# A change to a kernel

A Trainium2 kernel in raw Bass. Each change is traced through the code before it is run; then its result is given, and at the end why.

## The inputs

From the reference program:

~~~python
D_MODEL = 1024
BATCH = 1
SEQ = 512
DEPTH = 2
CHUNK = 64
D_MIX = D_MODEL
CONV_CH = D_MIX // 4
CONV_WIDTH = 31
HEAD_DIM = 64
N_Q_HEADS = (D_MIX // 2) // HEAD_DIM
N_KV_HEADS = 2
Q_PER_KV = N_Q_HEADS // N_KV_HEADS
ATTN_WIDTH = N_Q_HEADS * HEAD_DIM
KV_WIDTH = N_KV_HEADS * HEAD_DIM
WINDOW = 128
WINDOW_CHUNKS = WINDOW // CHUNK
ROPE_THETA = 500000.0
ROPE_DIM = HEAD_DIM // 4
GMLP_WIDTH = D_MIX // 4
GMLP_HEADS = 4
GMLP_HEAD_DIM = GMLP_WIDTH // GMLP_HEADS
GMLP_BLOCK = 128
OFF_CONV = 0
OFF_Q = OFF_CONV + 2 * CONV_CH
OFF_K = OFF_Q + ATTN_WIDTH
OFF_V = OFF_K + KV_WIDTH
OFF_GMLP = OFF_V + KV_WIDTH
D_IN = OFF_GMLP + 2 * GMLP_WIDTH
N_EXPERTS = 16
N_GROUPS = 4
EXPERTS_PER_GROUP = N_EXPERTS // N_GROUPS
TOP_K = 2
D_EXPERT = D_MODEL // 2
LN_EPS = 1e-5
DN_ALPHA = (2 * DEPTH) ** 0.25
DN_BETA = (8 * DEPTH) ** -0.25
kernel_name = 'hybrid_conv_swa_gmlp_moe_block'
_drawn_inputs = setup_inputs
def setup_inputs(seed: int = 0) -> dict:
    key = jax.random.key(seed)
    ks = jax.random.split(key, 24)
    f32 = jnp.float32
    def nrm(k, shape, scale):
        return jax.random.normal(k, shape, f32) * scale
    return {
        'x': nrm(ks[0], (BATCH, SEQ, D_MODEL), 1.0),
        'w_in': nrm(ks[1], (DEPTH, D_MODEL, D_IN), D_MODEL ** -0.5),
        'b_in': nrm(ks[2], (DEPTH, D_IN), 0.02),
        'conv_w': nrm(ks[3], (DEPTH, CONV_WIDTH, CONV_CH), CONV_WIDTH ** -0.5),
        'conv_b': nrm(ks[4], (DEPTH, CONV_CH), 0.02),
        'conv_ln_g': 1.0 + nrm(ks[5], (DEPTH, CONV_CH), 0.02),
        'conv_ln_b': nrm(ks[6], (DEPTH, CONV_CH), 0.02),
        'attn_sinks': nrm(ks[7], (DEPTH, N_Q_HEADS), 0.5),
        'gmlp_ln_g': 1.0 + nrm(ks[8], (DEPTH, GMLP_WIDTH), 0.02),
        'gmlp_ln_b': nrm(ks[9], (DEPTH, GMLP_WIDTH), 0.02),
        'gmlp_w_s': nrm(ks[10], (DEPTH, GMLP_HEADS, GMLP_BLOCK, GMLP_BLOCK), GMLP_BLOCK ** -0.5),
        'gmlp_b_s': 1.0 + nrm(ks[11], (DEPTH, GMLP_HEADS, GMLP_BLOCK), 0.02),
        'w_out': nrm(ks[12], (DEPTH, D_MIX, D_MODEL), (D_MIX ** -0.5) * DN_BETA),
        'b_out': nrm(ks[13], (DEPTH, D_MODEL), 0.02),
        'ln_mix_g': 1.0 + nrm(ks[14], (DEPTH, D_MODEL), 0.02),
        'ln_mix_b': nrm(ks[15], (DEPTH, D_MODEL), 0.02),
        'w_router': nrm(ks[16], (D_MODEL, N_EXPERTS), D_MODEL ** -0.5),
        'router_bias': nrm(ks[17], (N_EXPERTS,), 0.01),
        'exp_w_gate': nrm(ks[18], (DEPTH, N_EXPERTS, D_MODEL, D_EXPERT), D_MODEL ** -0.5),
        'exp_w_up': nrm(ks[19], (DEPTH, N_EXPERTS, D_MODEL, D_EXPERT), D_MODEL ** -0.5),
        'exp_w_down': nrm(ks[20], (DEPTH, N_EXPERTS, D_EXPERT, D_MODEL), (D_EXPERT ** -0.5) * DN_BETA),
        'ln_ffn_g': 1.0 + nrm(ks[21], (DEPTH, D_MODEL), 0.02),
        'ln_ffn_b': nrm(ks[22], (DEPTH, D_MODEL), 0.02),
    }
def setup_inputs(seed=0):
    import zlib
    import numpy as np
    out = dict(_drawn_inputs(seed))
    spreads = {}
    factors = {'conv_b': 3.059,
     'conv_ln_g': 4.06,
     'conv_ln_b': 5.261,
     'attn_sinks': 29.626,
     'gmlp_ln_g': 5.831,
     'gmlp_ln_b': 7.469,
     'gmlp_b_s': 5.387}
    for name, (base, spread) in spreads.items():
        noise = np.random.default_rng([zlib.crc32(name.encode()), seed]).standard_normal(out[name].shape)
        drawn = base * np.exp(spread * noise) if base else spread * noise
        out[name] = __import__('jax').numpy.asarray(drawn.astype(out[name].dtype))
    for name, factor in factors.items():
        out[name] = (out[name] * factor).astype(out[name].dtype)
    return out
~~~

## The kernel

This version passes the check below. Parts that the changes do not touch are left out, as marked.

~~~python
from contextlib import ExitStack
import numpy as np
import concourse.bass as bass
from concourse import mybir
F32 = mybir.dt.float32
BF16 = mybir.dt.bfloat16
I32 = mybir.dt.int32
F32R = mybir.dt.float32r
ALU = mybir.AluOpType
ACT = mybir.ActivationFunctionType
AX = mybir.AxisListType
P = 128
D = 1024
KD = D // P
T = 512
TT = T // P
DEPTH = 2
# ... lines 18 to 30 left out
FE = D // 2
KF = FE // P
EPS = 1e-5
ALPHA = (2 * DEPTH) ** 0.25
# ... lines 35 to 38 left out
C_BIN, C_CW, C_CB, C_CG, C_CLB, C_SINK, C_RB = 0, 14, 76, 78, 80, 82, 90
# ... lines 40 to 52 left out
def build(nc, a):
    ctx = ExitStack()
    with ctx:
        def sem(name):
            return ctx.enter_context(nc.semaphore(name))
# ... lines 58 to 64 left out
        xtok = sb("xtok", [P, TT, D])
# ... lines 66 to 69 left out
        xg, ysb, sg = moemem[:, 0:1024], moemem[:, 1024:2048], moemem[:, 2048:2560]
# ... lines 71 to 78 left out
        ycomb = [slot[0][1][:, D * j:D * j + D] for j in range(TT)]
# ... lines 80 to 96 left out
        col = sb("col", [P, NCOL])
        wr = sg[:, 0:KD * E].rearrange("p (k e) -> p k e", k=KD)
        ident = cst[:, K_ID:K_ID + P]
        onesc = sb("onesc", [P, P])
        onesb = sb("onesb", [P, P], BF16)
        utri = sb("utri", [P, P], BF16)
        selb = sb("selb", [P, TT, E], BF16)
        small = sb("small", [P, 160])
        startf = sb("startf", [P, DEPTH, E + 1])
        starti = sb("starti", [P, DEPTH * (E + 1)], I32)
        toki = sb("toki", [P, MAXCH], I32)
        gatef = sb("gatef", [P, MAXCH])
        gather_idx = sb("gather_idx", [P, 1], I32)
        scatter_idx = sb("scatter_idx", [P, 1], I32)
        gate_cur = sb("gate_cur", [P, 1])
# ... lines 112 to 117 stand in the diff
        rstd = small[:, 32:36]
        cve, crs = small[:, 36:40], small[:, 40:44]
        last_tok = small[:, 44:45]
        last_hot = xTh[:, 2048:2560]
        y_parts = [x[:, 0:1024] for x in (xTh, xTl)]
        bnm = [small[:, 112 + 12 * j:124 + 12 * j] for j in range(TT)]
        smax, snmax, ses, ssum = ([small[:, 48 + 32 * b + 8 * i:56 + 32 * b + 8 * i] for b in range(2)]
                                  for i in range(4))
        lg, ex, sel, lose, key, oh1, oh2, kk = (
            scr[:, 64 * i:64 * i + 64].rearrange("p (j e) -> p j e", j=TT) for i in range(8))
        oh12 = scr[:, 320:448].rearrange("p (r n) -> p r n", r=2)
        pr = scr[:, 512:608].rearrange("p (g m) -> p g m", m=6)
        gsc, gkey, ing = (scr[:, 608 + 16 * i:624 + 16 * i].rearrange("p (j g) -> p j g", j=TT) for i in range(3))
        r4 = [scr[:, 656 + 4 * i:660 + 4 * i] for i in range(6)]
        beat = scr[:, 1920:2176].rearrange("p (g m) -> p g m", m=EG * EG)
# ... lines 133 to 152 left out
        bank = [ctx.enter_context(nc.psum_tensor(f"bank{i}", [P, 512], F32)) for i in range(8)]
        x1d = [nc.dram_tensor(f"x1_rows{l}", [T, D], F32, kind="Internal").ap() for l in range(DEPTH)]
        yd = [nc.dram_tensor(f"y_rows{l}", [T, D], F32, kind="Internal").ap() for l in range(DEPTH)]
        const_in, ones_set = sem("const_in"), sem("ones_set")
        col_in, mixc_in, row_in, gm_in = sem("col_in"), sem("mixc_in"), sem("row_in"), sem("gm_in")
        xT_in = [sem(f"xT_in{i}") for i in range(4)]
        xtok_in, wr_in = sem("xtok_in"), sem("wr_in")
        wraw_in = [sem(f"wraw_in{i}") for i in range(2)]
        rows_in = sem("rows_in")
        wexp_in = [[sem(f"{n}_in{r}") for n in ("gate", "up", "down")] for r in range(2)]
        dve_chain, pool_chain = sem("dve_chain"), sem("pool_chain")
        xT_high, xT_low = sem("xT_high"), sem("xT_low")
        head_in = [sem(f"head_in{i}") for i in range(4)]
        head_high, head_low, eps_set = sem("head_high"), sem("head_low"), sem("eps_set")
        piece_high, piece_low, last_low = sem("piece_high"), sem("piece_low"), sem("last_low")
        proj_done = sem("proj_done")
        proj_act, proj_dve = sem("proj_act"), sem("proj_dve")
        sig_set, glu_read, rot_done, rot_used = sem("sig_set"), sem("glu_read"), sem("rot_done"), sem("rot_used")
        odd_taps, odd_copied, conv_acc, mean_done, cen_set, sq_set, var_done, cvar_set, crs_set, diag_set, spread_done = (
            sem(n) for n in ("odd_taps", "odd_copied", "conv_acc", "mean_done", "cen_set", "sq_set", "var_done",
                             "cvar_set", "crs_set", "diag_set", "spread_done"))
        conv_norm, conv_raw, conv_high, conv_low = (
            sem(n) for n in ("conv_norm", "conv_raw", "conv_high", "conv_low"))
        v_turned, v_set, voff_in = sem("v_turned"), sem("v_set"), sem("voff_in")
        gv_turned, gvar_set, grstd_set, gvh_set, gvn_set, gm_done, gm_raw, gm_high, gm_low = (
            sem(n) for n in ("gv_turned", "gvar_set", "grstd_set", "gvh_set", "gvn_set", "gm_done",
                             "gm_raw", "gm_high", "gm_low"))
        ws_zeroed = sem("ws_zeroed")
        mask_set, s_done, s_max, p_done, pn_done, pt_done, pt_act, pt_dve, o_done, o_high, o_low = (
# ... lines 182 to 189 stand in the diff
            first_hot, first_done, first_set, start_set, lgT_done, lgT_set = (
            sem(n) for n in ("lg_done", "rt_sub", "rt_exp", "rt_sel", "rk_done", "rt_hot", "tab_done", "tab_set",
                             "rt_late", "late_done", "late_set", "first_hot", "first_done", "first_set", "start_set",
                             "lgT_done", "lgT_set"))
        idx_set, gathered, dst_set = sem("idx_set"), sem("gathered"), sem("dst_set")
        gather_sent, scatter_sent = sem("gather_sent"), sem("scatter_sent")
        cur_set, scattered = sem("cur_set"), sem("scattered")
        xg_turned, xgT_high, xgT_low = sem("xg_turned"), sem("xgT_high"), sem("xgT_low")
        half_high, half_low, half_low_pool, half_used = (
            sem(n) for n in ("half_high", "half_low", "half_low_pool", "half_used"))
        split_done = [sem(f"{n}_split") for n in ("gate", "up", "down")]
        he_first = sem("he_first")
        sg_set, he_set, he_turned, heT_high, heT_low, y_set = (
            sem(n) for n in ("sg_set", "he_set", "he_turned", "heT_high", "heT_low", "y_set"))
        y_in = [sem(f"y_in{i}") for i in range(TT)]
        row_set = [sem(f"row_set{j}") for j in range(TT)]
        y_filled, yl_set, last_set, y_added = sem("y_filled"), sem("yl_set"), sem("last_set"), sem("y_added")
        out_stored = sem("out_stored")
# ... lines 208 to 211 left out
            return first_chunk(eng, l - 1, E) if l > 0 else 0
        def chunk_loops(eng, l, body, ready=None):
            starts = [first_chunk(eng, l, e) for e in range(3)]
            if ready:
                ready()
            for r in range(2):
                with eng.Fori(starts[r], starts[r + 1]) as c:
                    body(c, 0, r)
            with eng.Fori(1, E // 2) as pair:
                starts = [first_chunk(eng, l, 2 * pair + r) for r in range(2)]
                for r in range(2):
                    if r == 1:
                        starts.append(first_chunk(eng, l, 2 * pair + 2))
                    with eng.Fori(starts[r], starts[r + 1]) as c:
                        body(c, pair, r)
# ... lines 227 to 233 stand in the diff
            return x[:, 512 * i:512 * i + 512].rearrange("p (k n) -> p k n", k=2)
        def halves(i):
            return i // 2, slice(2048 * (i % 2), 2048 * (i % 2) + 2048), i % SLOTS
        def halves_done(c, piece, back=0):
            return c * HALVES + (2 * (piece + 1) + SLOTS - HALVES * back)
        def lows_done(c, i):
            return c * (HALVES - 1) + (i + 1 if i < POOL_HALF else i)
        @block.sync
        def _(sp):
            def mix_params(l):
                sp.dma_start(mixc, a["mixc"]).then_inc(mixc_in, 16)
                sp.dma_start(rowm, a["rowm"][l].partition_broadcast(P)).then_inc(row_in, 16)
                ws = a["ws_t"][l].rearrange("h j i -> j h i")
                sp.dma_start(wsT[0:64, :, :], ws[0:64, :, :]).then_inc(gm_in, 16)
                sp.dma_start(wsT[64:P, :, 64:P], ws[64:P, :, 64:P]).then_inc(gm_in, 16)
# ... lines 249 to 275 left out
            for l in range(DEPTH):
                if l == 0:
# ... lines 278 to 283 left out
                    sp.sem_inc(wraw_in[0], 16)
# ... lines 285 to 316 left out
                sp.wait_ge(ln_out, TT * (l + 1))
# ... lines 318 to 330 left out
                if l + 1 == DEPTH:
                    load_choices(l)
            for j in range(TT):
                sp.wait_ge(row_set[j], DEPTH)
# ... lines 335 to 337 left out
        def _(pe):
# ... lines 339 to 342 left out
            def project(l):
                task = [0]
                def channels(q, m, part=None):
                    t = task[0]
                    c = slice(0, T) if part is None else slice(T // 2 * part, T // 2 * part + T // 2)
                    if t >= 4 and t - 2 in PROJ_ACT:
                        pe.wait_ge(proj_act, l * len(PROJ_ACT) + PROJ_ACT.index(t - 2) + 1)
                    elif t >= 4:
                        pe.wait_ge(proj_dve, l * len(PROJ_DVE) + PROJ_DVE.index(t - 2) + 1)
# ... lines 352 to 357 left out
                    if part != 0:
# ... lines 359 to 381 left out
                else:
# ... lines 383 to 385 left out
                    for part in range(2):
                        task[0] = 0
                        pe.wait_ge(tr_low, 2 * TT * q + 4 * (part + 1))
                        channels(0, 0, part)
                        channels(0, 1, part)
                        channels(1, 0, part)
                        if part == 0:
                            turn(q, 2)
                            turn(q, 3)
                        channels(1, 1, part)
# ... lines 396 to 419 left out
            def turn_values(l):
                if l == 0:
                    pe.wait_ge(const_in, 16)
                pe.wait_ge(proj_act, l * len(PROJ_ACT) + PROJ_ACT.index(9) + 1)
# ... lines 424 to 427 left out
            def turn_gates(l):
                pe.wait_ge(proj_act, l * len(PROJ_ACT) + PROJ_ACT.index(11) + 1)
# ... lines 430 to 512 left out
            def out_rows(l, n, j, lo, hi):
                for k in range(lo, hi):
# ... lines 515 to 517 left out
                    elif k % 4 == 0:
# ... lines 519 to 541 left out
            def turn(q, j):
                if q % 2:
                    pe.wait_ge(row_set[j], q // 2 + 1)
                else:
                    pe.wait_ge(ln_out, TT * (q // 2) + j + 1)
# ... lines 547 to 550 left out
            def logits_high(l, j):
                if j == 0:
                    pe.wait_ge(tr_low, 2 * (TT * 2 * l + 1))
                elif j == 1:
# ... lines 555 to 669 left out
            def add_choices(l, end):
# ... lines 671 to 674 left out
                def chosen(j, part):
                    if j == 0 and part == 0:
                        pe.wait_ge(last_set, l + 1)
                        pe.wait_ge(y_set, end + (l + 1))
                    if j == 0 and part == 1:
                        pe.wait_ge(yl_set, l + 1)
                    for h in range(2):
                        mm = pe.matmul(bank[2 * j + h][:, :], last_hot[:, P * j:P * j + P],
                                       y_parts[part][:, 512 * h:512 * h + 512], start=False, stop=(part == 1))
# ... lines 684 to 688 left out
                chosen(0, 1).then_inc(y_added, 1)
                whole(1, 1)
                chosen(1, 0)
                chosen(1, 1).then_inc(y_added, 1)
                for j in range(2, TT):
# ... lines 694 to 696 left out
                    chosen(j, 1).then_inc(y_added, 1)
            pe.sem_inc(half_used, SLOTS)
            for l in range(DEPTH):
# ... lines 700 to 720 left out
                logits_low(l, 1)
                for j in (2, 3):
                    logits_high(l, j)
                    logits_low(l, j)
                turn_scores(l)
                first = chunks_before(pe, l)
                route(l)
                pe.sem_inc(he_turned, 2)
                pe.wait_ge(tab_set, l + 1)
                for i in range(2):
                    turn_gathered(first, l, i)
                late_tables(l)
                with pe.Fori(first_chunk(pe, l, 0), first_chunk(pe, l, E)) as c:
                    chunk(l, c)
                end = first_chunk(pe, l, E)
# ... lines 736 to 741 stand in the diff
                act.wait_ge(proj_done, PROJ * l + t + 1)
                return bank[t if t < 4 else t % 2][:, :]
            def piece(l, q):
                n = PIECES * l + q
                act.wait_ge(wraw_in[n % 2], 16 * (n // 2 + 1))
                if q in PIECE_FREE:
                    act.wait_ge(proj_done, PROJ * l + PIECE_FREE[q])
                elif q == PIECES - 1:
                    act.wait_ge(op_quarter, l + 1)
                act.activation(wh[(n + l) % SLOTS][:, :], wraw[n % 2], ACT.Copy).then_inc(piece_high, 1)
            def project(l):
                if l == 0:
                    for i in range(4):
                        act.wait_ge(head_in[i], 16)
                        act.activation(head(wh[0], i), head(wraw[0], i), ACT.Copy).then_inc(head_high, 1)
                        act.wait_ge(xT_in[i], 16)
                        act.activation(xparts[0][:, 2 * i:2 * i + 2, :], xraw[:, 2 * i:2 * i + 2, :], ACT.Copy)\
                           .then_inc(xT_high, 1)
                    act.wait_ge(head_high, 4)
                    act.sem_inc(piece_high, 1)
# ... lines 762 to 765 left out
                for m in range(2):
# ... lines 767 to 769 left out
                    act.activation(u[:, m, :], src, ACT.Sigmoid, bias=bias(2 * m)).then_inc(sig_set, 1)
                    act.wait_ge(sig_set, 2 * l + m + 1)
                    act.sem_inc(proj_act, 1)
                piece(l, 3)
                for m in range(4):
# ... lines 775 to 777 left out
                    act.activation(qr[:, m, :], src, ACT.Identity, bias=bias(4 + m)).then_inc(proj_act, 1)
# ... lines 779 to 783 left out
                act.activation(kr, src, ACT.Identity, bias=bias(8)).then_inc(proj_act, 1)
                src = tile(l, 9)
                act.activation(vT, src, ACT.Identity, bias=bias(9)).then_inc(proj_act, 1)
# ... lines 787 to 803 left out
            def gated(l, t, out):
                src = tile(l, t)
                act.activation(out, src, ACT.Gelu_apprx_tanh, bias=bias(t)).then_inc(proj_act, 1)
            def odd_copy(l, m):
                act.wait_ge(odd_taps, 2 * l + m + 1)
                act.activation(cv[:, m, :], bank[7 - 4 * m][:, :], ACT.Copy).then_inc(odd_copied, 1)
            def conv_squares(l):
                for m in range(2):
                    act.wait_ge(cen_set, 2 * l + m + 1)
                    act.activation(tmp[:, T * m:T * m + T], cv[:, m, :], ACT.Square).then_inc(sq_set, 1)
            def conv_silu(l):
                for m in range(2):
                    act.wait_ge(conv_norm, 2 * l + m + 1)
                    act.activation(cv[:, m, :], cv[:, m, :], ACT.Silu, bias=col[:, C_CLB + m:C_CLB + m + 1],
                                   scale=col[:, C_CG + m:C_CG + m + 1]).then_inc(conv_raw, 1)
            def conv_split(l):
                act.wait_ge(proj_done, PROJ * (l + 1))
                for m in range(2):
                    act.wait_ge(conv_raw, 2 * l + m + 1)
                    act.activation(xparts[0][:, m, :], cv[:, m, :], ACT.Copy).then_inc(conv_high, 1)
            def gm_split(l, m):
                act.wait_ge(gm_raw, 2 * l + m + 1)
                act.activation(xparts[0][:, 6 + m, :], gmr[:, m, :], ACT.Copy).then_inc(gm_high, 1)
            def softmax(l, b):
# ... lines 828 to 831 left out
                act.activation(ses[b % 2], ses[b % 2], ACT.Exp)
                for h in range(NQ):
                    x = act.activation(Pm[b % 2][:, h, :], bank[4 + h // 4][:, P * (h % 4):P * (h % 4) + P],
                                       ACT.Exp, bias=snmax[b % 2][:, h:h + 1], scale=HD ** -0.5,
                                       accum_out=ssum[b % 2][:, h:h + 1])
                x.then_inc(p_done, 1)
            def copy_turned(l, b):
                n = TT * l + b
                act.wait_ge(pt_done, n + 1)
                if b > 0:
                    act.wait_ge(o_done, n)
                act.activation(PT[:, 0:4, :], bank[6][:, :].rearrange("p (h q) -> p h q", h=4), ACT.Copy)\
                   .then_inc(pt_act, 1)
            def heads_high(l, b):
                n = TT * l + b
# ... lines 847 to 852 stand in the diff
                    act.activation(xparts[0][:, 4 * i:4 * i + 4, P * j:P * j + P],
                                   turned(q, j, i)[:, :].rearrange("p (k t) -> p k t", k=4), ACT.Copy)\
                       .then_inc(tr_high, 1)
            def scaled(q, j):
                act.wait_ge(ln_rstd, TT * q + j + 1)
                act.wait_ge(ln_norm, TT * q + j + 1)
                act.activation(xtok[:, j, :], xtok[:, j, :], ACT.Copy, scale=rstd[:, j:j + 1]).then_inc(ln_scaled, 1)
            def hidden_high(c, l, i):
                act.wait_ge(he_turned, c * 2 + (2 * l + 1 + i))
                act.activation(heT[0][:, 2 * i:2 * i + 2, :],
                               bank[4 + 3 * i][:, 0:256].rearrange("p (k t) -> p k t", k=2), ACT.Copy)\
                   .then_inc(heT_high, 1)
            def result(c, l, back):
                act.wait_ge(half_used, halves_done(c, 2, back))
                act.wait_ge(cur_set, c + (l + 2 - back))
                act.activation(ysb[:, 0:512], bank[5][:, :], ACT.Copy, scale=gate_cur[:, :])
                act.activation(ysb[:, 512:1024], bank[6][:, :], ACT.Copy, scale=gate_cur[:, :]).then_inc(y_set, 1)
            def last_result(c, l):
                act.wait_ge(half_used, halves_done(c, 2, 1))
                act.wait_ge(cur_set, c + (l + 1))
                for n in range(2):
                    x = act.activation(y_parts[0][:, 512 * n:512 * n + 512], bank[5 + n][:, :], ACT.Copy, scale=gate_cur[:, :])
                x.then_inc(y_set, 1)
            def half_high_part(c, i, l, pair, r):
# ... lines 877 to 880 left out
                act.activation(wh[s][:, :], slot[r][p][:, cols], ACT.Copy).then_inc(half_high, 1)
            def gathered_high(c, l, i):
                act.wait_ge(xg_turned, c * 2 + (2 * l + 1 + i))
                act.activation(xgT[0][:, 4 * i:4 * i + 4, :], bank[2 + i][:, :].rearrange("p (k t) -> p k t", k=4),
                               ACT.Copy).then_inc(xgT_high, 1)
# ... lines 886 to 902 left out
            act.sem_inc(sg_set, 1)
            for l in range(DEPTH):
# ... lines 905 to 914 left out
                if l == 0:
                    act.wait_ge(wr_in, 16)
                    act.activation(wrp[0], wr[:, :, :], ACT.Copy).then_inc(wr_high, 1)
                piece(l, PIECES - 1)
                scaled(2 * l, 0)
                scaled(2 * l, 1)
                columns_high(2 * l, 0)
                scaled(2 * l, 2)
                for j in range(1, TT):
                    columns_high(2 * l, j)
                act.activation(idle[:, 0:1], eps, ACT.Exp)
                for j in range(TT):
                    act.wait_ge(lgT_done, TT * l + j + 1)
                    act.activation(lgT[:, P * j:P * j + P], bank[score_bank(j)][0:2 * E, 0:P], ACT.Copy).then_inc(lgT_set, 1)
                act.wait_ge(rt_sub, l + 1)
                act.activation(ex, lg, ACT.Exp).then_inc(rt_exp, 1)
                act.activation(idle[:, 1:2], eps, ACT.Silu)
                act.wait_ge(start_set, l + 1)
                chunk_loops(act, l, lambda c, pair, r: chunk(l, c, pair, r))
                end = first_chunk(act, l, E)
                for i in range(2):
                    hidden_high(end, l, i)
                if l + 1 < DEPTH:
                    act.wait_ge(half_used, halves_done(end, 1, 1))
                    piece(l + 1, 0)
# ... lines 940 to 947 stand in the diff
                    columns_high(2 * l + 1, 2)
# ... lines 949 to 956 stand in the diff
            def link(x):
                chain[0] += 1
                x.then_inc(dve_chain, 1)
                dve.wait_ge(dve_chain, chain[0])
            def norm_stats(src, j, halves):
                for i, s in enumerate(src):
                    link(dve.bn_stats(bn6[:, 6 * i:6 * i + 6], s))
                link(dve.bn_aggr(mv[:, 2 * j:2 * j + 2], bn6[:, 0:6 * halves]))
            def low(out, src, high):
                return dve.tensor_tensor(out, src, high.bitcast(F32), ALU.subtract)
            def rope(l, n, x):
                dve.wait_ge(rot_done, 5 * l + n + 1)
                dve.wait_ge(mixc_in, 16 * (l + 1))
                link(dve.tensor_tensor(tmp[:, 0:T], bank[4 + n % 2][:, :], sinT, ALU.mult))
                link(dve.tensor_tensor(x, x, cosT, ALU.mult))
                link(dve.tensor_tensor(x, x, tmp[:, 0:T], ALU.add))
                dve.sem_inc(rot_used, 1)
            def gate_conv(l, m):
# ... lines 975 to 978 left out
                dve.sem_inc(proj_dve, 1)
                dve.sem_inc(glu_read, 1)
            def taps(m, lo, hi):
                w = C_CW + TAPS * m
                acc = [bank[6 - 4 * m][:, :], bank[7 - 4 * m][:, :]]
                for k in range(lo, hi):
# ... lines 985 to 987 left out
                    elif k == 1:
# ... lines 989 to 991 left out
                    chain[0] += 1
                    y.then_inc(dve_chain, 1)
                    dve.wait_ge(dve_chain, chain[0] - 1)
                if hi == TAPS:
                    dve.wait_ge(dve_chain, chain[0])
                    dve.sem_inc(odd_taps, 1)
# ... lines 998 to 1000 left out
            def softmax_max(l, b):
# ... lines 1002 to 1011 left out
                dve.sem_inc(s_max, 1)
# ... lines 1013 to 1034 left out
                    low(xparts[1][:, m, :], cv[:, m, :], xparts[0][:, m, :]).then_inc(conv_low, 1)
            def gm_lows(l, m):
                dve.wait_ge(gm_high, 2 * l + m + 1)
                low(xparts[1][:, 6 + m, :], gmr[:, m, :], xparts[0][:, 6 + m, :]).then_inc(gm_low, 1)
            def heads_low(l, b):
                dve.wait_ge(o_high, TT * l + b + 1)
                h, w = (x[:, 2:6, P * b:P * b + P].rearrange("p m (c q) -> p m c q", c=2) for x in xparts)
                low(w, bank[3][:, :].rearrange("p (c m q) -> p m c q", c=2, m=4), h).then_inc(o_low, 1)
            def columns_low(q, j):
                for i in range(2):
                    dve.wait_ge(tr_high, 2 * (TT * q + j) + i + 1)
                    h, w = (x[:, 4 * i:4 * i + 4, P * j:P * j + P] for x in xparts)
                    low(w, turned(q, j, i)[:, :].rearrange("p (k t) -> p k t", k=4), h).then_inc(tr_low, 1)
            def piece_lows(l, q):
                n = PIECES * l + q
                dve.wait_ge(piece_high, n + 1)
# ... lines 1051 to 1056 stand in the diff
                else:
                    dve.wait_ge(op_done, TT * l + j + 1)
                    add_mix(l, j, 1)
                    link(dve.bn_aggr(mv[:, 2 * j:2 * j + 2], bnm[j]))
                link(dve.tensor_scalar(ve[:, j:j + 1], mv[:, 2 * j + 1:2 * j + 2],
                                       EPS / ALPHA ** 2 if ffn else EPS, None, ALU.add))
                dve.sem_inc(ln_var, 1)
            def add_mix(l, j, n):
                x = xtok[:, j, 512 * n:512 * n + 512]
                link(dve.scalar_tensor_tensor(x, x, ALPHA, bank[4 * n + j][:, :], ALU.mult, ALU.add))
                link(dve.bn_stats(bnm[j][:, 6 * n:6 * n + 6], x))
            def norm_out(l, j, ffn):
                q = TT * (2 * l + ffn) + j
                dve.wait_ge(ln_rstd, q + 1)
                dve.wait_ge(ln_norm, q + 1)
                if not ffn:
                    dve.wait_ge(ln_out, TT * l + j)
                dve.scalar_tensor_tensor(xtok[:, j, :], xtok[:, j, :], rstd[:, j:j + 1], rows3[:, 1 if ffn else 2, :],
                                         ALU.mult, ALU.add).then_inc(row_set[j] if ffn else ln_out, 1)
# ... lines 1076 to 1082 left out
            def hot_last(l):
                at = dve.value_load(starti[0:1, bass.ds(l * (E + 1) + E, 1)], min_val=1, max_val=MAXCH - 1)
                link(dve.tensor_copy(last_tok, toki[:, bass.ds(at - 1, 1)]))
                iota = cst[:, K_IOTA:K_IOTA + P]
                for j in range(TT):
                    x = dve.tensor_scalar(last_hot[:, P * j:P * j + P], iota, float(P * j), last_tok,
                                          ALU.add, ALU.is_equal)
                x.then_inc(last_set, 1)
            def norm_mix(l):
                dve.wait_ge(rows_in, 32 * l + 16)
                for j in range(TT):
                    norm_in(l, j, 0)
                    dve.scalar_tensor_tensor(xtok[:, j, :], xtok[:, j, :], mv[:, 2 * j:2 * j + 1],
                                             rows3[:, 1, :], ALU.subtract, ALU.mult).then_inc(ln_norm, 1)
                    if j == TT - 1:
                        norm_out(l, j, 0)
                    if j >= 2:
                        columns_low(2 * l, j - 2)
            def norm_ffn(l, j):
                norm_in(l, j, 1)
                for h in range(2):
                    c = slice(512 * h, 512 * h + 512)
# ... lines 1105 to 1112 stand in the diff
                link(dve.memset(scr[:, 1920:2176], 0.0))
                dve.wait_ge(lg_done, l + 1)
                ps = bank[2][:, 0:TT * E].rearrange("p (j e) -> p j e", j=TT)
                top, tot, s1, s2, m1, m2 = r4
                link(dve.tensor_reduce(top, ps, AX.X, ALU.max))
                link(dve.tensor_tensor(lg, ps, bc3(top, E), ALU.subtract))
                dve.sem_inc(rt_sub, 1)
                dve.wait_ge(rt_exp, l + 1)
                link(dve.tensor_reduce(tot, ex, AX.X, ALU.add))
                rb = col[:, C_RB:C_RB + E].unsqueeze(1).broadcast_to([P, TT, E])
                link(dve.tensor_tensor(sel, rb, bc3(tot, E), ALU.mult))
                link(dve.tensor_tensor(sel, ex, sel, ALU.add))
                s4 = sel.rearrange("p j (g m) -> p (j g) m", g=G)
                dve.tensor_tensor(pr[:, :, 0:3], s4[:, :, 0:3], s4[:, :, 1:4], ALU.add)
                dve.tensor_tensor(pr[:, :, 3:5], s4[:, :, 0:2], s4[:, :, 2:4], ALU.add)
# ... lines 1128 to 1144 left out
                dve.sem_inc(rt_sel, 1)
# ... lines 1146 to 1187 left out
                dve.sem_inc(tab_set, 1)
                link(dve.tensor_tensor(m1, gt[:, 0:TT], gt[:, TT:2 * TT], ALU.add))
                link(dve.reciprocal(m1, m1))
                dve.scalar_tensor_tensor(gt[:, 0:TT], gt[:, 0:TT], 1.0 / ALPHA, m1, ALU.mult, ALU.mult)
                link(dve.scalar_tensor_tensor(gt[:, TT:2 * TT], gt[:, TT:2 * TT], 1.0 / ALPHA, m1, ALU.mult, ALU.mult))
# ... lines 1193 to 1208 left out
            def half_low_part(c, i, r):
# ... lines 1210 to 1212 left out
                if i in (1, 3):
                    dve.wait_ge(half_low, lows_done(c, i))
                    dve.sem_inc(split_done[p], 1)
            def gathered_low(c, i):
                dve.wait_ge(xgT_high, c * 2 + (1 + i))
                low(xgT[1][:, 4 * i:4 * i + 4, :], bank[2 + i][:, :].rearrange("p (k t) -> p k t", k=4),
                    xgT[0][:, 4 * i:4 * i + 4, :]).then_inc(xgT_low, 1)
            def chunk(l, c, pair, r):
                gathered_low(c, 0)
                hidden_low(c, l, 0)
                hidden_low(c, l, 1)
                half_low_part(c, 0, r)
                gathered_low(c, 1)
                for i in range(1, POOL_HALF):
                    half_low_part(c, i, r)
                hidden(c)
            dve.memset(onesc[:, :], 1.0 / CONV).then_inc(ones_set, 1)
# ... lines 1230 to 1235 stand in the diff
                dve.wait_ge(head_high, i + 1)
                low(head(wl[0], i), head(wraw[0], i), head(wh[0], i)).then_inc(head_low, 1)
                dve.wait_ge(xT_high, i + 1)
                low(xparts[1][:, 2 * i:2 * i + 2, :], xraw[:, 2 * i:2 * i + 2, :], xparts[0][:, 2 * i:2 * i + 2, :])\
                    .then_inc(xT_low, 1)
            dve.wait_ge(head_low, 4)
            dve.sem_inc(piece_low, 1)
            piece_lows(0, 1)
            for l in range(DEPTH):
                dve.wait_ge(col_in, 16 * (l + 1))
                link(dve.memset(glu[:, :, 0:TAPS - 1], 0.0))
                gate_conv(l, 0)
                taps(0, 0, 16)
                gate_conv(l, 1)
                taps(0, 16, TAPS)
# ... lines 1251 to 1262 left out
                dve.sem_inc(mask_set, 1)
# ... lines 1264 to 1267 left out
                dve.sem_inc(v_set, 1)
# ... lines 1269 to 1278 left out
                dve.tensor_scalar(cve, bank[7][:, 0:TT], EPS, None, ALU.add).then_inc(cvar_set, 1)
# ... lines 1280 to 1283 left out
                link(dve.tensor_scalar(ve, mv.rearrange("p (j s) -> p s j", s=2)[:, 1, :], EPS, None, ALU.add))
                dve.sem_inc(gvar_set, 1)
# ... lines 1286 to 1290 left out
                for j in range(TT):
                    link(dve.tensor_scalar(gv[:, j, :], gsrc[j], mv[:, 2 * j:2 * j + 1], rstd[:, j:j + 1],
                                           ALU.subtract, ALU.mult))
                dve.sem_inc(gvh_set, 1)
# ... lines 1295 to 1322 left out
                low(wl[(n + l) % SLOTS][:, :], wraw[n % 2], wh[(n + l) % SLOTS][:, :]).then_inc(last_low, 1)
                for j in range(TT):
                    dve.wait_ge(xb_done, TT * l + j + 1)
                    dve.wait_ge(op_half, TT * l + j + 1)
                    add_mix(l, j, 0)
                norm_mix(l)
                for j in range(2, TT):
                    columns_low(2 * l, j)
                route(l)
                dve.wait_ge(start_set, l + 1)
                chunk_loops(dve, l, lambda c, pair, r: chunk(l, c, pair, r), lambda: late_out(l))
                end = first_chunk(dve, l, E)
                for i in range(2):
                    hidden_low(end, l, i)
                hot_last(l)
                if l + 1 < DEPTH:
                    piece_lows(l + 1, 0)
# ... lines 1340 to 1352 stand in the diff
        @block.gpsimd
        def _(pool):
            chain = [0]
            def link(x):
                chain[0] += 1
                x.then_inc(pool_chain, 1)
                pool.wait_ge(pool_chain, chain[0])
            def piece_lows(l, q):
                n = PIECES * l + q
                pool.wait_ge(piece_high, n + 1)
                pool.tensor_tensor(wl[(n + l) % SLOTS][:, :], wraw[n % 2], wh[(n + l) % SLOTS][:, :].bitcast(F32), ALU.subtract)\
                    .then_inc(piece_low, 1)
            def norm(l, ffn):
                q = 2 * l + ffn
# ... lines 1367 to 1393 stand in the diff
            def store(to, l, j):
                pool.wait_ge(ln_out, TT * l + j + 1)
                return pool.dma_start(to[P * j:P * j + P, :], xtok[:, j, :])
            def gather(c, l):
                pool.tensor_copy(gather_idx[:, :], toki[:, bass.ds(c, 1)]).then_inc(idx_set, 1)
                pool.wait_ge(idx_set, c + (l + 1))
                gather_rows(l, gather_idx)
            def gather_rows(l, rows):
                pool.sem_inc(gather_sent, 1)
                pool.indirect_dma_start(xg, None, x1d[l], bass.IndirectOffsetOnAxis(ap=rows[:, :], axis=0),
                                        bounds_check=T - 1, oob_is_err=False).then_inc(gathered, 16)
            def scatter(c, l, back):
                pool.wait_ge(dst_set, c + (l + 2 - back))
                pool.wait_ge(y_set, c + (l + 2 - back))
                pool.sem_inc(scatter_sent, 1)
                pool.indirect_dma_start(yd[l], bass.IndirectOffsetOnAxis(ap=scatter_idx[:, :], axis=0), ysb, None,
                                        bounds_check=T - 1, oob_is_err=False, compute_op=ALU.add).then_inc(scattered, 16)
            def chunk(l, c, r):
# ... lines 1412 to 1421 left out
                pool.sem_inc(split_done[p], 1)
# ... lines 1423 to 1426 left out
            for l in range(DEPTH):
# ... lines 1428 to 1440 left out
                pool.tensor_tensor(rstd, ve, mhalf, ALU.pow).then_inc(grstd_set, 1)
# ... lines 1442 to 1445 left out
                pool.sem_inc(gvn_set, 1)
# ... lines 1447 to 1450 left out
                link(pool.tensor_scalar(rows3[:, 0, :], rows3[:, 0, :], 1.0 / ALPHA, None, ALU.mult))
# ... lines 1452 to 1458 left out
                pool.wait_ge(x1_stored, 16 * TT * (l + 1))
# ... lines 1460 to 1463 left out
                pool.sem_inc(idx_set, 1)
# ... lines 1465 to 1497 left out
def kernel(**inputs):
# ... lines 1499 to 1507 left out
    rows = np.concatenate([np.arange(CONV), CONV + qcols, np.arange(CONV + NQ * HD, D)])
    w_in = np.ascontiguousarray(x["w_in"][:, :, cols])
    b_in = x["b_in"][:, cols]
    def columns(v):
        return v.reshape(DEPTH, -1, P).transpose(0, 2, 1)
    conv_w = x["conv_w"].transpose(0, 2, 1).reshape(DEPTH, 2, P, TAPS).transpose(0, 2, 1, 3).reshape(DEPTH, P, 2 * TAPS)
    percol = np.concatenate([
        columns(b_in), conv_w, columns(x["conv_b"]), columns(x["conv_ln_g"]), columns(x["conv_ln_b"]),
        np.broadcast_to(x["attn_sinks"][:, None, :], (DEPTH, P, NQ)),
        np.broadcast_to(x["router_bias"][None, None, :], (DEPTH, P, E))], axis=2)
    const, mixc = constants()
    arrays = {
        "x": x["x"].reshape(T, D), "x_t": np.ascontiguousarray(x["x"].reshape(T, D).T),
# ... lines 1521 to 1526 left out
        "exp_w_gate": x["exp_w_gate"].reshape(DEPTH * E, D, FE), "exp_w_up": x["exp_w_up"].reshape(DEPTH * E, D, FE),
        "exp_w_down": x["exp_w_down"].reshape(DEPTH * E, FE, D),
# ... lines 1529 to 1532 left out
    a["out"] = nc.dram_tensor("out_x", (T, D), F32, kind="ExternalOutput").ap()
    build(nc, a)
    r = run_bass_kernel_spmd(nc, [{f"in_{n}": v for n, v in arrays.items()}], core_ids=[0])
    return r.results[0]["out_x"].reshape(1, T, D)
~~~

## The check

Each version is built for the chip and then run in the instruction-level simulator with its race detector on. The run must end, and the outputs must be finite and agree with the reference within bounds. A version can fail by a data race, a semaphore race, a deadlock, NaN or inf, wrong values, a read of memory that it has not written, or a refusal by the build. The simulator fills memory that was never written with NaN and refuses most reads of bytes that still belong to an earlier tile. The race detector takes semaphore waits and drains, with what follows from them, as order. Queue order serves between TensorE's matmuls and transposes, except in the row-tile case below; on another engine it does not order a compute instruction's write after an earlier compute instruction's read, whatever the distance. It also counts as data races, when nothing orders them, two engines on one PSUM bank and 32-partition quadrant, reads included; two matmuls from different row tiles of one tiling mode into one bank and quadrant; and two Pool instructions in which different Q7 cores both read or both write the same 16 partitions, the cores being counted from each operand's start partition. A wait on an engine's compute instruction covers its earlier compute instructions. Most reads of SBUF or PSUM bytes last written under another tensor's name are refused, padding included.

## Change 1, to the kernel above

~~~diff
--- before.py
+++ after.py
@@ -112,6 +112,7 @@
         idle = sb("idle", [P, 2])
         eps = small[:, 0:1]
         mhalf = small[:, 1:5]
+        eps_ffn = small[:, 5:6]
         bn6 = small[:, 8:20]
         mv = small[:, 20:28]
         ve = small[:, 28:32]
@@ -182,8 +183,8 @@
             sem(n) for n in ("mask_set", "s_done", "s_max", "p_done", "pn_done", "pt_done", "pt_act", "pt_dve",
                              "o_done", "o_high", "o_low"))
         xb_done, op_quarter, op_half, op_done = sem("xb_done"), sem("op_quarter"), sem("op_half"), sem("op_done")
-        ln_var, ln_rstd, ln_norm, ln_scaled, ln_out = (
-            sem(n) for n in ("ln_var", "ln_rstd", "ln_norm", "ln_scaled", "ln_out"))
+        act_chain, act_mean, act_var, ln_var, ln_rstd, ln_norm, ln_scaled, ln_out = (
+            sem(n) for n in ("act_chain", "act_mean", "act_var", "ln_var", "ln_rstd", "ln_norm", "ln_scaled", "ln_out"))
         x1_stored, tr_done, tr_high, tr_low = sem("x1_stored"), sem("tr_done"), sem("tr_high"), sem("tr_low")
         wr_high, wr_low = sem("wr_high"), sem("wr_low")
         lg_done, rt_sub, rt_exp, rt_sel, rk_done, rt_hot, tab_done, tab_set, rt_late, late_done, late_set, \
@@ -227,7 +228,13 @@
         def turned(q, j, i):
             return bank[2 * j + i] if q % 2 else bank[4 * i + j]
         def shifted(l, ffn):
-            return (0, 2) if ffn and l + 1 < DEPTH else (0, 1, 2)
+            if ffn:
+                return (2,) if l + 1 < DEPTH else (1,)
+            return (0, 1, 2)
+        def by_act(l):
+            return (1,) if l + 1 < DEPTH else (1, 3)
+        def act_tiles(l, j):
+            return sum(len(by_act(i)) for i in range(l)) + by_act(l).index(j) + 1
         def score_bank(j):
             return (0, 4, 1, 5)[j]
         def head(x, i):
@@ -736,6 +743,7 @@
                 add_choices(l, end)
         @block.scalar
         def _(act):
+            chain = [0]
             def bias(i):
                 return col[:, C_BIN + i:C_BIN + i + 1]
             def tile(l, t):
@@ -847,6 +855,26 @@
                 act.wait_ge(o_done, n + 1)
                 act.activation(xparts[0][:, 2:6, P * b:P * b + P].rearrange("p m (c q) -> p m c q", c=2),
                                bank[3][:, :].rearrange("p (c m q) -> p m c q", c=2, m=4), ACT.Copy).then_inc(o_high, 1)
+            def link(x):
+                chain[0] += 1
+                x.then_inc(act_chain, 1)
+                act.wait_ge(act_chain, chain[0])
+            def stats(l, j):
+                act.wait_ge(y_added, TT * l + j + 1)
+                sums, part, squares, rest = (small[:, 112 + 12 * j + i:112 + 12 * j + i + n]
+                                             for i, n in ((0, 2), (2, 1), (3, 2), (5, 1)))
+                mean = mv[:, 2 * j:2 * j + 1]
+                for h in range(2):
+                    link(act.activation(ysb[:, 512 * h:512 * h + 512], bank[2 * j + h][:, :], ACT.Identity,
+                                        accum_out=sums[:, h:h + 1]))
+                link(act.activation(part, sums[:, 1:2], ACT.Copy, scale=1.0 / D))
+                link(act.activation(mean, sums[:, 0:1], ACT.Identity, bias=part, scale=1.0 / D))
+                act.sem_inc(act_mean, 1)
+                for h in range(2):
+                    link(act.activation(ysb[:, 512 * h:512 * h + 512], bank[2 * j + h][:, :], ACT.Square,
+                                        bias=mean, scale=-1.0, accum_out=squares[:, h:h + 1]))
+                link(act.activation(rest, squares[:, 1:2], ACT.Identity, bias=eps_ffn, scale=1.0 / D))
+                act.activation(ve[:, j:j + 1], squares[:, 0:1], ACT.Identity, bias=rest, scale=1.0 / D).then_inc(act_var, 1)
             def columns_high(q, j):
                 act.wait_ge(tr_done, TT * q + j + 1)
                 for i in range(2):
@@ -940,8 +968,8 @@
                     act.wait_ge(half_used, halves_done(end, 1, 1) + 1)
                     piece(l + 1, 1)
                 last_result(end, l)
+                stats(l, 1)
                 if l + 1 < DEPTH:
-                    scaled(2 * l + 1, 0)
                     columns_high(2 * l + 1, 0)
                     columns_high(2 * l + 1, 1)
                     scaled(2 * l + 1, 2)
@@ -949,8 +977,8 @@
                     columns_high(2 * l + 1, 3)
                     piece(l + 1, 2)
                 else:
-                    for j in range(TT - 1):
-                        scaled(2 * l + 1, j)
+                    scaled(2 * l + 1, 1)
+                    stats(l, 3)
         @block.vector
         def _(dve):
             chain = [0]
@@ -1051,6 +1079,10 @@
                 low(wl[(n + l) % SLOTS][:, :], wraw[n % 2], wh[(n + l) % SLOTS][:, :]).then_inc(piece_low, 1)
             def norm_in(l, j, ffn):
                 q = 2 * l + ffn
+                if ffn and j in by_act(l):
+                    dve.wait_ge(act_mean, act_tiles(l, j))
+                    dve.sem_inc(ln_var, 1)
+                    return
                 if ffn:
                     dve.wait_ge(y_added, TT * l + j + 1)
                     norm_stats([bank[2 * j][:, :], bank[2 * j + 1][:, :]], j, 2)
@@ -1105,8 +1137,6 @@
                     x = dve.scalar_tensor_tensor(xtok[:, j, c], bank[2 * j + h][:, :], mv[:, 2 * j:2 * j + 1],
                                                  rows3[:, 0, c], ALU.subtract, ALU.mult)
                 x.then_inc(ln_norm, 1)
-                if j not in shifted(l, 1):
-                    norm_out(l, j, 1)
             def bc3(x, n):
                 return x.unsqueeze(2).broadcast_to([P, x.shape[1], n])
             def route(l):
@@ -1230,6 +1260,7 @@
             dve.memset(onesb[:, :], 1.0).then_inc(ones_set, 1)
             dve.sem_inc(he_set, 1)
             link(dve.memset(eps, EPS))
+            link(dve.memset(eps_ffn, EPS / ALPHA ** 2))
             link(dve.memset(mhalf, -0.5))
             dve.sem_inc(eps_set, 1)
             for i in range(4):
@@ -1340,13 +1371,18 @@
                 last_low_part(l, end)
                 dve.wait_ge(rows_in, 32 * l + 32)
                 norm_ffn(l, 0)
+                norm_out(l, 0, 1)
                 norm_ffn(l, 1)
                 if l + 1 < DEPTH:
+                    norm_out(l, 1, 1)
                     columns_low(2 * l + 1, 0)
                     columns_low(2 * l + 1, 1)
                     piece_lows(l + 1, 1)
                 norm_ffn(l, 2)
                 norm_ffn(l, 3)
+                if l + 1 == DEPTH:
+                    norm_out(l, 2, 1)
+                norm_out(l, 3, 1)
                 if l + 1 < DEPTH:
                     columns_low(2 * l + 1, 2)
                     columns_low(2 * l + 1, 3)
@@ -1367,27 +1403,24 @@
                 before = l * (len(shifted(0, 0)) + len(shifted(0, 1))) + (len(shifted(l, 0)) if ffn else 0)
                 def spread_of(j):
                     pool.wait_ge(ln_var, TT * q + j + 1)
+                    if ffn and j in by_act(l):
+                        pool.wait_ge(act_var, act_tiles(l, j))
                     pool.tensor_tensor(rstd[:, j:j + 1], ve[:, j:j + 1], mhalf[:, 0:1], ALU.pow).then_inc(ln_rstd, 1)
                 def shift(j):
                     if j in shifted(l, ffn):
                         pool.wait_ge(ln_scaled, before + shifted(l, ffn).index(j) + 1)
                         pool.tensor_tensor(xtok[:, j, :], xtok[:, j, :], rows3[:, 1 if ffn else 2, :], ALU.add)\
                             .then_inc(row_set[j] if ffn else ln_out, 1)
-                if ffn:
-                    spread_of(0)
-                for j in range(TT):
-                    if not ffn:
+                if not ffn:
+                    for j in range(TT):
                         spread_of(j)
-                    elif l + 1 == DEPTH:
-                        if j + 1 < TT:
-                            spread_of(j + 1)
-                    elif j == 0:
-                        spread_of(1)
-                    elif j > 1:
+                        shift(j)
+                        store(x1d[l], l, j).then_inc(x1_stored, 16)
+                else:
+                    for j in range(TT - 1):
                         spread_of(j)
-                    shift(j)
-                    if not ffn:
-                        store(x1d[l], l, j).then_inc(x1_stored, 16)
+                    shift(shifted(l, 1)[0])
+                    spread_of(TT - 1)
                 if ffn and l + 1 < DEPTH:
                     pool.wait_ge(piece_low, (PIECES - 1) * (l + 1) + 2)
                     piece_lows(l + 1, 2)
~~~

### Trace

1. The diff in order.
 - `eps_ffn = small[:, 5:6]`: a new column of `small`.
 - New semaphores `act_chain`, `act_mean`, `act_var`.
 - `shifted(l, 1)` becomes (2,) for l=0 and (1,) for l=1. New `by_act`: (1,) for l=0, (1, 3) for l=1. New `act_tiles` counts tiles.
 - ACT `chain`, `link` and `stats(l, j)`: reads banks 2j and 2j+1; writes `ysb`, `small[112+12j .. 118+12j]`, `mv[2j]` and `ve[j]`.
 - ACT tail: `stats(l, 1)` after `last_result`; l=0 drops `scaled(1, 0)`; l=1 runs `scaled(3, 1)`, then `stats(1, 3)`.
 - DVE `norm_in`: early return for ACT tiles, on `act_mean`.
 - DVE `norm_ffn`: the trailing `norm_out` is removed.
 - DVE setup: memset of `eps_ffn`.
 - DVE tail: explicit `norm_out` calls.
 - Pool `norm`: an `act_var` wait in `spread_of`, and a new loop order.

2. `small` columns. `eps` is 0, `mhalf` is 1:5, `bn6` is 8:20, so column 5 overlaps none of these. It is written by `link(dve.memset(eps_ffn, ...))` before `dve.sem_inc(eps_set, 1)`. The softmax scratch ends at 48+32+24+8 = 112. For j=1 `stats` uses columns 124 to 129, for j=3 148 to 153, both inside `bnm[j]`. The mix phase finished with `bnm` before the experts ran, and `y_added` follows from that work. Each pass writes `sums` or `squares` through `accum_out` before it is read. No clash is visible here.

3. Does the scratch write to `ysb` meet a scatter that still reads it? `scatter` uses `ysb` as a DMA source, which completes only at `scattered`. `stats` first waits `act.wait_ge(y_added, TT * l + j + 1)`. The increments for this come at the end of the TensorE sums, which include the combined rows loaded back from `yd`. The exact waits of that load are in lines left out, so order before the load rests on them. `last_result` writes `y_parts[0]`, not `ysb`. The printed lines show no fault.

4. ACT's own chain. The two Identity passes over banks 2 and 3, the `part` Copy and the `mean` write each go through `link`, which waits on `act_chain`. Each later read of a pointer operand therefore follows a semaphore wait. The Trainium skill's page on VectorE, "VectorE: DVE Perf Modes", says queue order does not make a same-engine read-after-write safe, also for an accumulator used as ScalarE's next scale; the links meet that. The last `ve` write needs `rest`, and its producer is linked. Closed.

5. Counts. `act_tiles(0, 1)` = 1; `act_tiles(1, 1)` = 1+0+1 = 2; `act_tiles(1, 3)` = 1+1+1 = 3. `stats` runs as (0,1), (1,1), (1,3), with one `act_mean` and one `act_var` each: values 1, 2, 3. Agreement. `ln_scaled`: layer 0 gives 3 in mix and 1 in ffn; `before` for ffn at l=0 is 3, so the shift waits 4; at l=1 it is 4+3 = 7, so 8. ACT sends `scaled` for exactly one ffn tile per layer. Agreement.

6. Can the queues lock? Layer 0: Pool runs spread 0, 1, 2, shift 2, spread 3. DVE runs ffn 0, out 0, ffn 1, out 1, columns_low 0 and 1, ffn 2, ffn 3, out 3. ACT runs stats 1, columns 0 and 1, then scaled 2. Out 0 needs `ln_rstd` 1, and spread 0 needs only `ln_var` 1. Out 1 needs `act_var` 1, from ACT without any DVE wait in between. Scaled 2 needs `ln_norm` 3 and `ln_rstd` 3, both ahead of DVE's out 3. Layer 1: ACT runs stats 1, scaled 1, stats 3; scaled 1 needs spread 1 and DVE's ffn 1. DVE's ffn 3 waits `act_mean` 3, which needs those and `y_added` 8 from TensorE. No cycle.

7. What may DVE do once `act_mean` arrives? The lines in ACT:
 `link(act.activation(mean, ...))`, then `act.sem_inc(act_mean, 1)`, then for h in 0, 1 a `Square` with input `bank[2 * j + h][:, :]`, `bias=mean`.
 The increment is sound for `mean`, since the link has completed it. But it comes before the two Square passes. For j=1 those read banks 2 and 3 on all 128 partitions.

8. DVE for l=0, j=1: `norm_in` does `dve.wait_ge(act_mean, 1)`, `dve.sem_inc(ln_var, 1)`, `return`. Control goes back to `norm_ffn`, whose next lines are the loop over h with `c = slice(...)` and `dve.scalar_tensor_tensor(xtok[:, j, c], bank[2 * j + h][:, :], mv[:, 2 * j:2 * j + 1], ...)`. It reads bank 2, then bank 3, on all four quadrants. Does any wait put this after the squares? `act_var` is waited only by Pool's `spread_of`, and DVE sees that through `ln_rstd` only in `norm_out(l, 1, 1)`, which stands after the reads. The preceding `norm_out(l, 0, 1)` waits `ln_rstd` 1, which concerns tile 0 and comes before Pool's wait on `act_var`.

9. The other direction: do the squares wait for DVE? Between `act_mean` and the last Square ACT waits only on `act_chain`, its own semaphore. So ACT's reads of banks 2 and 3 and DVE's reads of the same banks are unordered both ways. Both are reads, but the Trainium skill's "PSUM — Partial Sum Buffer" page states that ScalarE-read with VectorE-read on one bank and quadrant collides and returns wrong data. The check counts such reads as a race too.

10. The same pattern recurs at l=1 for j=1 (banks 2, 3) and j=3 (banks 6, 7). Elsewhere: DVE's tile 0 reads are banks 0 and 1, disjoint from ACT's 2 and 3. TensorE's transposes of row 1 into banks 2 and 3 wait `row_set[1]`, hence `ln_rstd` 2 and `act_var`, so those are ordered.

11. Weighing. Counts, scratch columns and queue progress hold as far as the lines show. The unordered reads of banks 2 and 3 by ACT's Square and DVE's `scalar_tensor_tensor` stand on every schedule, first in layer 0, tile 1. The forecast is a PSUM bank conflict reported as a data race.

Verdict before the run: it fails with a data race (chance of passing: 5 in 100).

### Result

The version failed with a data race.

~~~text
PsumBankConflict: PSUM bank conflict (core 0): DVE READ(bank2) and the earlier Activation READ(bank2) both use PSUM bank 2, partitions 0-31, and nothing orders them: the earlier instruction is Activation instruction #336 and engine DVE is only synchronized with Activation instructions through #335.
Prior Instruction I-3576 : ACT Activation out=[dt.float32@moemem_set+1024:[[2560, 128], [1, 512]], dt.float32@small_set+127:[[160, 128], [1, 1]]] in=[dt.float32@bank2_set:[[512, 128], [1, 512]], dt.float32@small_set+22:[[160, 128], [1, 1]], -1, 0] func=ActivationFunctionType.Square  update:S[act_chain]++1
Current Instruction I-5136 : DVE TensorScalarPtr out=[dt.float32@xtok_set+1024:[[4096, 128], [1, 512]]] in=[dt.float32@bank2_set:[[512, 128], [1, 512]], dt.float32@small_set+22:[[160, 128], [1, 1]], dt.float32@w_gate0_set:[[4096, 128], [1, 512]]] op0=AluOpType.subtract reverse0=False op1=AluOpType.mult reverse1=False apply_transpose=False is_tensor_scalar_addr=False is_scalar_tensor_tensor=True is_tensor_tensor_scan=False negate_second_output=False 
~~~

## Trying a fix

Steps 7 to 9 found it: Activation #336 is the first `Square` pass of `stats(0, 1)` on `bank2`, and DVE, synchronized through #335 by `act_mean`, reads that bank. Squaring the copy already in `ysb` ends ACT's bank reads before `act_mean`, also for step 10's tiles.

~~~diff
--- before.py
+++ after.py
@@ -872,5 +872,5 @@
                 act.sem_inc(act_mean, 1)
                 for h in range(2):
-                    link(act.activation(ysb[:, 512 * h:512 * h + 512], bank[2 * j + h][:, :], ACT.Square,
+                    link(act.activation(ysb[:, 512 * h:512 * h + 512], ysb[:, 512 * h:512 * h + 512], ACT.Square,
                                         bias=mean, scale=-1.0, accum_out=squares[:, h:h + 1]))
                 link(act.activation(rest, squares[:, 1:2], ACT.Identity, bias=eps_ffn, scale=1.0 / D))
~~~

The two linked Identity passes fill `ysb` with the float32 bank values before `act_mean`, so every ACT read of the banks precedes DVE's reads in all three tiles. No count changes. The in-place `Square` is elementwise and its input is linked. The remaining risk is a left-out user of `ysb`'s bytes, which now must keep the copy intact between the passes, or a second fault hidden behind the first; both look unlikely. Chance of passing: 88 in 100.

The patched version passed the check.

The pass confirms that the fault is gone for all three ACT tiles, in the simulator; the patched version was not run on a chip. The patch cures it: ACT's last read of the banks now comes before `act_mean`. The split of the statistics and the overlap of the squares with DVE both stay, and nothing of the change is given up. In exchange, the squares depend on `ysb` staying intact between the passes.

## Why change 1 failed

The rule is in the check's text and on the Trainium skill's PSUM page: two engines on one bank and quadrant collide, reads included. In the kernel before the change DVE took these statistics itself, so ACT's Square did not exist. A run on the chip would be harmed where the streams overlap: the page measured ScalarE-read with VectorE-read raising `PSUM_COLLISION` and returning wrong data.

The trace in hindsight. Steps 7 to 9 decided it, and they hold. The recounts hold too: scratch columns 124 to 129 and 148 to 153, `act_tiles` 1, 2, 3, and `ln_scaled` waits of 4 and 8.

Step 10's recurrences in layer 1 (banks 2, 3 and 6, 7) were not reached in the failing version if, as is likely, it stopped in layer 0; the patched version ends ACT's reads before `act_mean` in all of them. Step 3 rested on left-out lines for the order of the scatter and the load from `yd`. The patched version keeps `ysb` as scratch, so its pass settles that doubt for the simulator. It also keeps the waits and the queue order of the failing version, so the pass bears out step 6's freedom from deadlock.

To carry over. When statistics over a PSUM bank move to another engine in several passes, check that the semaphore releasing the second reader is raised after the last pass over that bank, not merely after the value that reader needs, or that another wait orders the two engines there; reads by two engines of one bank and quadrant collide as well.
